# A change to a kernel

A Trainium2 kernel in raw Bass. Each change is traced through the code before it is run; then its result is given, and at the end why.

## The inputs

From the reference program:

~~~python
D_MODEL = 1024
BATCH = 1
SEQ = 1024
DEPTH = 2
DEC_BATCH = 8
DEC_SEQ = 1
PAST_LEN = 8192
PAGE_SIZE = 128
CONV_W = 4
D_RG = D_MODEL
RG_HEADS = 8
RG_BW = D_RG // RG_HEADS
RG_C = 8.0
D_ML = D_MODEL
ML_HEADS = 4
ML_DH = D_ML // ML_HEADS
D_RET = D_MODEL
RET_HEADS = 4
RET_DH = D_RET // RET_HEADS
N_BRANCH = 3
CHUNK = 128
ROPE_BASE = 10000.0
EPS = 1e-6
IN_SPLITS = (D_RG, D_RG, D_ML, D_ML, D_RET, D_RET, D_RET, D_RET, N_BRANCH * D_MODEL)
D_IN = 2 * D_RG + 2 * D_ML + 4 * D_RET + N_BRANCH * D_MODEL
kernel_name = 'hybrid_rglru_mlstm_retention_step'
~~~

The reference program's inputs, by name, type and shape:

~~~text
x_prompt: float32 [1, 1024, 1024]
x_sample: float32 [8, 1, 1024]
c_prompt: float32 [1, 1024]
c_sample: float32 [8, 1024]
state_rg_h: float32 [2, 8, 1024]
state_rg_conv: float32 [2, 8, 3, 1024]
state_ml_C: float32 [2, 8, 4, 256, 256]
state_ml_n: float32 [2, 8, 4, 256]
state_ml_m: float32 [2, 8, 4]
state_ml_conv: float32 [2, 8, 3, 1024]
state_ret_S: float32 [2, 8, 4, 256, 256]
w_ada: float32 [2, 1024, 3072]
b_ada: float32 [2, 3072]
norm_pre: float32 [2, 1024]
norm_post: float32 [2, 1024]
w_in: float32 [2, 1024, 11264]
rg_conv_w: float32 [2, 4, 1024]
rg_conv_b: float32 [2, 1024]
rg_w_a: float32 [2, 8, 128, 128]
rg_b_a: float32 [2, 1024]
rg_w_x: float32 [2, 8, 128, 128]
rg_b_x: float32 [2, 1024]
rg_lambda: float32 [2, 1024]
ml_conv_w: float32 [2, 4, 1024]
ml_conv_b: float32 [2, 1024]
ml_w_q: float32 [2, 4, 256, 256]
ml_w_k: float32 [2, 4, 256, 256]
ml_w_v: float32 [2, 4, 256, 256]
ml_w_if: float32 [2, 3072, 8]
ml_b_if: float32 [2, 8]
ml_skip: float32 [2, 1024]
ml_gn: float32 [2, 1024]
ret_gn: float32 [2, 1024]
w_out: float32 [2, 1024, 1024]
~~~

## The kernel

This version passes the check below. Parts that the changes do not touch are left out, as marked.

~~~python
from contextlib import ExitStack
import numpy as np
import concourse.bass as bass
from concourse import mybir
F32 = mybir.dt.float32
F32R = mybir.dt.float32r
ACT = mybir.ActivationFunctionType
ALU = mybir.AluOpType
P = 128
DEPTH, D, SEQ, NB = 2, 1024, 1024, 8
T = SEQ + NB
KT = D // P
NG, GW = 3, T // 3
HEADS, DH, CONV = 4, 256, 4
CH, NC = 128, SEQ // 128
EPS = 1e-6
# ... lines 17 to 24 stand in the diff
_o = 0
for _n, _w in (("b_ada", 24), ("norm_pre", 8), ("norm_post", 8), ("rg_conv_w", 32), ("rg_conv_b", 8),
# ... lines 27 to 31 left out
CR, CD = 8, 64
DMA_CREDIT = ("xsp0", "xsp1", "cs_st0", "cs_st1", "st_out")
N_PROJ = 3 * (NIN + NOUT)
# ... lines 35 to 46 left out
def build(nc, io):
    with ExitStack() as ctx:
        def sb(name, shape, dt=F32):
            return ctx.enter_context(nc.sbuf_tensor(name, shape, dt))
# ... lines 51 to 57 left out
        uH = sb("uH", [P, KT, T], F32R)
        uL = sb("uL", [P, KT, T], F32R)
        xm = sb("xm", [P, KT, T])
        wraw = [sb(f"wraw{s}", [P, KT * P]) for s in range(2)]
        wH = [sb(f"wH{s}", [P, KT, P], F32R) for s in range(2)]
        wL = [sb(f"wL{s}", [P, KT, P], F32R) for s in range(2)]
# ... lines 64 to 71 stand in the diff
        nsp = sb("nsp", [P, 2, KT])
        rcs = sb("rcs", [P, KT, 3, NB])
        mcs = sb("mcs", [P, KT, 3, NB])
        rcsn = sb("rcsn", [P, KT, 3, NB])
        mcsn = sb("mcsn", [P, KT, 3, NB])
# ... lines 77 to 83 left out
        mc = sb("mc", [4, 10])
        mcols = sb("mcols", [4, 3, NC])
        exr = sb("exr", [4, 4, NB])
        smx = sb("smx", [4, 4, NB])
# ... lines 88 to 91 left out
        fj = [sb(f"fj{s}", [P, 2, HCOL]) for s in range(2)]
# ... lines 93 to 95 left out
        sm = sb("sm", [P, 64])
# ... lines 97 to 99 left out
        W_SIZE = 15720
        work = sb("work", [P, W_SIZE])
# ... lines 102 to 107 stand in the diff
        xt = [wv(T * (5 + i), T) for i in range(2)]
        wt = [wv(12000 + 1536 * i, 1536).rearrange("p (m j i) -> p m j i", m=3, j=2) for i in range(2)]
        xj = [wv(1036 * i, 1035) for i in range(2)]
# ... lines 111 to 118 stand in the diff
        qt = wv(0, 2 * T).rearrange("p (a t) -> p a t", a=2)
        kt = wv(2 * T, 2 * T).rearrange("p (a t) -> p a t", a=2)
        vt = wv(4 * T, 2 * T).rearrange("p (a t) -> p a t", a=2)
        tg = [wv((6 + i) * T, T) for i in range(3)]
# ... lines 123 to 135 left out
        hn = wv(B1 + 2053, 257)
        wqk = wv(B1, 1024).rearrange("p (m i j) -> p m i j", m=2, i=2)
        rtmp = [wv(B1 + T * i, T) for i in range(2)]
# ... lines 139 to 157 stand in the diff
                eng.sem_inc(S[n], CD if n in DMA_CREDIT else CR)
        def settle(eng):
            eng.sem_inc(S["settled"], 1)
        def pcol(name, i, n=1):
# ... lines 162 to 169 stand in the diff
        def load_state(sp, n8, b):
            sp.wait_ge(S[f"cs_st{b % 2}"], CD + 64 * n8 + 16 * (b // 2))
            settle(sp)
            sp.wait_ge(S["hs_mm"], CR + 8 * n8 + b - 1)
            settle(sp)
            sp.dma_start(cst[b % 2][:, :, :], io["st_in"][n8, :, b]).then_inc(S[f"cs_in{b % 2}"], 16)
        @block.sync
        def _(sp):
            open_balance(sp, "sp")
            for dst, name in ((ident, "ident"), (ones, "ones"), (mask, "mask"), (rcol, "rcol"),
                              (cT, "cT")):
                sp.dma_start(dst[:], io[name]).then_inc(S["const_in"], 16)
            sp.dma_start(dret[:, :, :], io["dret"]).then_inc(S["const_in"], 16)
# ... lines 183 to 190 stand in the diff
                    sp.dma_start(dst[:], io[name][l]).then_inc(S["par_in"], 16)
                sp.dma_start(io["xkeep"], xm[:, :, :]).then_inc(S["spill"], 16)
                for h in range(HEADS):
                    sp.wait_ge(S["ab_mm"], CR + 4 * l + h - 1)
                    sp.dma_start(wt[h % 2].rearrange("p m j i -> p (m j i)"), io["wqkvT"][l, h]).then_inc(S[f"wt_in{h % 2}"], 16)
                with sp.Fori(0, KT // 2) as i:
                    for s in range(2):
                        j = 2 * i + s
                        sp.wait_ge(S["evac"], CR + evs(l, XML0 + j, 2))
# ... lines 200 to 216 stand in the diff
                sp.dma_start(io["p_conv"][l], pcn[:, :, :, :]).then_inc(S["out_st"], 16)
                for ml in (False, True):
                    with sp.Fori(0, HEADS) as h:
# ... lines 220 to 222 left out
                        if ml:
                            sp.wait_ge(S["br_done"], CR + n8)
                            sp.wait_ge(S["xsp0"], CD + 128 * (l + 1))
                            sp.wait_ge(S["xsp1"], CD + 128 * (l + 1))
# ... lines 227 to 246 left out
                for k in range(KT):
# ... lines 248 to 252 left out
                    sp.dma_start(xt[k % 2], io["xkeep"][:, k, :]).then_inc(S[f"xt_in{k % 2}"], 16)
                sp.wait_ge(S["out_st"], 96 * (l + 1))
                sp.wait_ge(S["st_out"], CD + 48 * 8 * (l + 1))
                for s in range(2):
                    sp.wait_ge(S[f"cs_st{s}"], CD + 64 * 8 * (l + 1))
                sp.sem_inc(S["sdone"], 1)
            sp.wait_ge(S["ldone"], CR + DEPTH)
            for k in range(KT):
                sp.dma_start(io["y"][k], xm[:, k, :]).then_inc(S["x_in"], 16)
            sp.wait_ge(S["x_in"], 48 * KT)
# ... lines 263 to 274 stand in the diff
                    pool.tensor_scalar(wH[s][:, :, :], raw, 1.0, 1.0, ALU.mult, ALU.mult).then_inc(S["hi_done"], 1)
                    pool.wait_ge(S["hi_done"], CR + t + 1)
# ... lines 277 to 286 stand in the diff
            def proj_group(l, t, s, g, hi=uH, lo=uL, bank=None, lag=3):
                if g == 0:
                    pe.wait_ge(S["split"], CR + l * NT + t + 1)
                pe.wait_ge(S["evac"], CR + evs(l, t, g) - lag)
                for k in range(KT):
                    for n, (w, x) in enumerate(((wH, hi), (wL, hi), (wH, lo))):
                        mm = pe.matmul(psum[:, g if bank is None else bank, 0:GW], w[s][:, k, :], x[:, k, g * GW:(g + 1) * GW],
                                       start=(k == 0 and n == 0), stop=(k == KT - 1 and n == 2))
                mm.then_inc(S["mm"], 1)
# ... lines 296 to 331 stand in the diff
                            c = (m // 2) * 16 + i * 8
                            mm = pe.matmul(psum[:, TK, c:c + 8], wt[h % 2][:, m, jj, i * P:(i + 1) * P],
                                           wif[:, 8 * m + 2 * h + jj, :], start=(n in (0, 4)), stop=(n in (3, 5)))
                    mm.then_inc(S["ab_mm"], 1)
# ... lines 336 to 354 stand in the diff
                        for m in range(3):
                            proj(l, RG0 + 6 * i + 3 * s + m, (3 * s + m) % 2)
# ... lines 357 to 359 left out
                        if s == 0:
                            pe.wait_ge(S["rows_in"], CR + l + 1)
# ... lines 362 to 382 left out
                def stage_a(n8, c, ml):
                    cs = slice(c * CH, (c + 1) * CH)
# ... lines 385 to 398 left out
                def stage_b(n8, c, ml):
                    cs, e = slice(c * CH, (c + 1) * CH), 257 if ml else 256
# ... lines 401 to 440 left out
                    mm.then_inc(S["red_mm"], 1)
                def chunks(l, h, n8, t0, ml):
# ... lines 443 to 449 stand in the diff
                        if slot == 0 and ml:
                            for d in range(2):
# ... lines 452 to 457 left out
                        if slot >= NC:
                            if slot == NC:
                                pe.wait_ge(S["kv_out"], CR + 8 * n8 + NC)
                            sample_sum(n8, slot - NC)
                settle(pe)
                with pe.Fori(0, HEADS) as h:
                    n8 = 8 * l + h
# ... lines 465 to 471 stand in the diff
                    chunks(l, h, n8, t0 + 6, False)
                settle(pe)
                with pe.Fori(0, HEADS) as h:
                    n8 = 8 * l + 4 + h
                    t0 = ML0 + 4 * h
                    pe.wait_ge(S["selh"], CR + 4 * l + h + 1)
                    pe.wait_ge(S["ht_done"], CR + 8 * n8)
                    pe.wait_ge(S["red_out"], CR + n8)
# ... lines 480 to 486 stand in the diff
                    for n in range(12):
                        m, a, g = n // 6, (n // 3) % 2, n % 3
# ... lines 489 to 492 left out
                        mm.then_inc(S["qk_mm"], 1)
# ... lines 494 to 509 left out
                with pe.Fori(0, KT // 2) as i:
                    for s in range(2):
                        proj(l, OUT0 + 2 * i + s, s)
                    for s in range(2):
                        pe.wait_ge(S["osq"], CR + KT * l + 2 * i + s + 1)
                        for g in range(NG):
                            mm = pe.matmul(psum[:, ST + g, 0:GW], ones[:, :], tok(sq[s], g), start=False, stop=True,
                                           skip_group_check=True)
                        mm.then_inc(S["osq_used"], 1)
        @block.scalar
        def _(act):
            open_balance(act, "act")
            def activate(*args, **kw):
                made = act.activation(*args, **kw)
                act.drain()
                return made
            def evacuate(l, t, dst, func=ACT.Copy, scale=1.0, groups=(0, 1, 2)):
                for g in groups:
# ... lines 528 to 552 stand in the diff
                    activate(tmp_n[k % 2][:, 0:SEQ], tmp_n[k % 2][:, 0:SEQ], ACT.Identity, bias=ada[:, k, 0:1],
                                   scale=s1[:, k, 0:1])
                    activate(uH[:, k, :], tmp_n[k % 2], ACT.Copy).then_inc(S["uH_ready"], 1)
                act.wait_ge(S["fold_zero"], CR + l + 1)
                for h in range(HEADS):
                    act.wait_ge(S["ab_mm"], CR + 4 * l + h + 1)
                    src = psum[:, TK, 0:32].rearrange("p (a i c) -> p a i c", a=2, i=2)
                    activate(fold[:, :, 2 * h:2 * h + 2, 0:4], src[:, :, :, 0:4], ACT.Copy)
                    activate(fold[:, :, 2 * h:2 * h + 2, 32:36], src[:, :, :, 4:8], ACT.Copy).then_inc(S["ab_out"], 1)
                act.wait_ge(S["xj_pad"], CR + l + 1)
                with act.Fori(0, KT // 2) as i:
                    for s in range(2):
                        n = KT * l + 2 * i + s
                        act.wait_ge(S["gp_done"], CR + n - 1)
                        act.wait_ge(S[f"xsp{s}"], CD + 32 * (4 * l + i))
                        evacuate(l, XML0 + 2 * i + s, xj[s][:, 3:3 + T])
# ... lines 569 to 582 stand in the diff
                        n = KT * l + j
                        t = RG0 + 3 * j
# ... lines 585 to 589 left out
                        activate(rg["sz"], rg["z"], ACT.Sigmoid).then_inc(S["rg_sig"], 1)
                        for g in range(NG):
                            act.wait_ge(S["rg_mm"], CR + 3 * n + g + 1)
# ... lines 593 to 598 left out
                        activate(rg["r"], rg["a"], ACT.Square).then_inc(S["rg_sq2"], 1)
                        act.wait_ge(S["rg_fac"], CR + n + 1)
                        activate(rg["t"], rg["r"], ACT.Sqrt, scale=1.0).then_inc(S["rg_sqrt"], 1)
                for a in range(2):
                    act.wait_ge(S["tr_mm"], CR + 2 * l + a + 1)
# ... lines 604 to 609 stand in the diff
                    q, cs = n // 3, slice((n % 3) * GW, (n % 3 + 1) * GW)
                    if n == 0:
                        act.wait_ge(S["br_done"], CR + n8)
                    if n >= 3:
# ... lines 614 to 621 stand in the diff
                        if slot < NC:
                            b = slot
                            act.wait_ge(S["kv_mm"], CR + 8 * n8 + slot + 1)
# ... lines 625 to 635 stand in the diff
                            act.wait_ge(S["h_ready"], CR + 8 * n8 + c)
# ... lines 637 to 644 stand in the diff
                    n8 = 8 * l + h
                    t0 = RET0 + 10 * h
                    act.wait_ge(S["ps_mm"], CR + 8 * n8)
                    act.wait_ge(S["rg_y"], CR + KT * (l + 1))
                    for a in range(2):
                        evacuate(l, t0 + a, qt[:, a, :])
                    for a in range(2):
                        evacuate(l, t0 + 2 + a, kt[:, a, :], scale=DH ** -0.5)
# ... lines 653 to 659 stand in the diff
                with act.Fori(0, HEADS) as h:
                    n8 = 8 * l + 4 + h
# ... lines 662 to 668 stand in the diff
                        dst = (qt, kt)[n // 6][:, (n // 3) % 2, :]
                        activate(tok(dst, n % 3), psum[:, TK + n % 4, 0:GW], ACT.Copy,
                                       scale=(1.0, DH ** -0.5)[n // 6]).then_inc(S["qk_ev"], 1)
                    act.wait_ge(S["vs_mm"], CR + 4 * l + h + 1)
                    activate(qs[:, 2, :, :].rearrange("p a b -> p (a b)"), psum[:, PS, 0:16], ACT.Copy).then_inc(S["vs_out"], 1)
# ... lines 674 to 696 left out
        def _(dve):
# ... lines 698 to 704 left out
            tt, ts, stt_, cp, rec, scan, memset, bn_stats, bn_aggr, nop = map(fenced, (
# ... lines 706 to 713 left out
            def conv(x, y, name, j, state, new, pout):
# ... lines 715 to 717 left out
                for tap in (2, 1, 0):
                    stt_(y[:, 0:SEQ], x[:, tap:tap + SEQ], pcol(w, tap * KT + j), y[:, 0:SEQ], ALU.mult, ALU.add)
                    stt_(y[:, SEQ:T].unsqueeze(1), state[:, bass.ds(j, 1), tap, :], pcol(w, tap * KT + j),
                         y[:, SEQ:T].unsqueeze(1), ALU.mult, ALU.add)
                cp(new[:, bass.ds(j, 1), 0:2, :], state[:, bass.ds(j, 1), 1:3, :])
                cp(new[:, bass.ds(j, 1), 2, :], x[:, 3 + SEQ:3 + T].unsqueeze(1))
                return cp(pcn[:, pout, bass.ds(j, 1), :], x[:, SEQ:SEQ + 3].unsqueeze(1))
# ... lines 725 to 732 stand in the diff
                memset(fold, 0.0).then_inc(S["fold_zero"], 1)
                lam = pcol("rg_lambda", 0, KT)
                stt_(sm[:, 16:24], lam, -1.0, lam, ALU.mult, ALU.max).then_inc(S["lam_abs"], 1)
                dve.wait_ge(S["lam_exp"], CR + l + 1)
# ... lines 737 to 743 left out
                ts(nsp[:, 0, :], sm[:, 48:56], -RG_C, None, ALU.mult)
                ts(nsp[:, 1, :], sm[:, 48:56], RG_C, None, ALU.mult)
                dve.wait_ge(S["sq_used"], CR + KT * (l + 1))
# ... lines 747 to 753 stand in the diff
                tt(gpo[:, :, :], ada[:, 2 * KT:, :], pcol("norm_post", 0, KT).unsqueeze(2).to_broadcast([P, KT, 10]),
                   ALU.mult).then_inc(S["ada_ready"], 1)
                def low(k):
                    dve.wait_ge(S["uH_ready"], CR + 2 * KT * l + k + 1)
                    tt(uL[:, k, :], tmp_n[k % 2], uH[:, k, :].bitcast(F32), ALU.subtract).then_inc(S["plane_ready"], 1)
                for k in range(KT):
# ... lines 760 to 762 left out
                    tt(t_[:, SEQ:T], t_[:, SEQ:T], ada[:, k, 1:9], ALU.add).then_inc(S["tmp_ready"], 1)
# ... lines 764 to 771 left out
                with dve.Fori(0, KT // 2) as i:
                    for s in range(2):
                        j = 2 * i + s
                        n = KT * l + j
                        dve.wait_ge(S["gp_done"], CR + n - 1)
                        dve.wait_ge(S[f"xsp{s}"], CD + 32 * (4 * l + i))
                        cp(fj[s][:, :, :].unsqueeze(2), fold[:, :, bass.ds(j, 1), :])
                        dve.wait_ge(S["evac"], CR + evs(l, XML0 + j, 2))
                        conv(xj[s], yj[s], "ml", j, mcs, mcsn, 1).then_inc(S["conv_done"], 1)
                        dve.wait_ge(S["sig_done"], CR + n + 1)
# ... lines 782 to 790 stand in the diff
                ts(R[3], R[2], 2.0, None, ALU.add)
                rec(R[3], R[3])
                tt(R[3], R[2], R[3], ALU.mult)
# ... lines 794 to 796 left out
                cs = [slice(c * CH, (c + 1) * CH) for c in range(NC)]
# ... lines 798 to 809 left out
                tt(exr[:, 0, :], mc[:, 0:NC], R[9][:, CH - 1:SEQ:CH], ALU.subtract)
                tt(smx[:, 0, :], R[6][:, SEQ:T], mm0[:, :], ALU.add)
                tt(smx[:, 1, :], smx[:, 0, :], R0[:, SEQ:T], ALU.max)
# ... lines 813 to 820 stand in the diff
                        j = 2 * i + s
                        n = KT * l + j
                        dve.wait_ge(S["evac"], CR + evs(l, RG0 + 3 * j, 2))
                        dve.wait_ge(S["rg_mm"], CR + 3 * n)
# ... lines 825 to 838 left out
                def chunks(l, h, n8, t0, ml):
                    e = 257 if ml else 256
                    for slot in range(NC + 2):
                        if slot < NC:
                            sample_value(n8, slot)
                        if slot < NC:
                            c = slot
                            dve.wait_ge(S["kv_out"], CR + 8 * n8 + c + 1)
                            dve.wait_ge(S["ps_mm"], CR + 8 * n8 + c - 1)
# ... lines 848 to 851 left out
                            ts(vw[c % 2][:, 0:e], vtok[c % 2][:, 0:e], w, None, ALU.mult).then_inc(S["vw_done"], 1)
                            dve.wait_ge(S["st_mm"], CR + 8 * n8 + c + 1)
                            if ml:
                                tt(sd[c % 2], psum[:, ST, 0:CH], dm[:, c * CH:(c + 1) * CH], ALU.mult).then_inc(S["sd_done"], 1)
# ... lines 856 to 861 stand in the diff
                            dec = bc[:, bass.ds(h, 1), 0, c] if ml else rcol[:, bass.ds(8 + h, 1)]
# ... lines 863 to 869 left out
                            dve.wait_ge(S["ht_mm"], CR + 8 * n8 + c)
                            tt(hn[:, 0:e], inter[:, 0:e], psum[:, PN1, 0:e], ALU.add).then_inc(S["h_ready"], 1)
# ... lines 872 to 878 left out
                            ts(sm[:, 12:13], sm[:, 7:8], sm[:, 11:12] if ml else EPS, None, ALU.add).then_inc(S["var_ready"], 1)
                        if slot >= 2:
                            c = slot - 2
                            dve.wait_ge(S["ht_mm"], CR + 8 * n8 + c + 1)
                            for a in range(2):
# ... lines 884 to 886 left out
                                    o = stt_(dst, src, pcol("ml_gn", 2 * h + a), xc2[:, a, c * CH:(c + 1) * CH], ALU.mult, ALU.add)
# ... lines 888 to 900 stand in the diff
                            sample_norm(l, h, n8, ml)
                def gate_mul(l, n8, t0, n):
                    cs = slice((n % 3) * GW, (n % 3 + 1) * GW)
                    dve.wait_ge(S["evac"], CR + evs(l, t0 + n // 3, n % 3))
                    x = tg[n // 6][:, cs]
                    tt(x, x, tg[2][:, cs], ALU.mult).then_inc(S["g_mul"], 1)
# ... lines 907 to 955 left out
                with dve.Fori(0, HEADS) as h:
                    n8 = 8 * l + h
                    t0 = RET0 + 10 * h
                    dve.wait_ge(S["rope_in"], 16 * (l + 1))
                    dve.wait_ge(S["st_out"], CD + 48 * n8)
                    for q, x in ((1, qt), (3, kt)):
                        dve.wait_ge(S["evac"], CR + evs(l, t0 + q, 2))
# ... lines 963 to 969 left out
                    cp(qs[:, 1, :, :], kt[:, :, SEQ:T])
                    dve.wait_ge(S["evac"], CR + evs(l, t0 + 5, 2))
# ... lines 972 to 978 stand in the diff
                settle(dve)
                with dve.Fori(0, HEADS) as h:
                    n8 = 8 * l + 4 + h
                    hh = 4 * l + h
                    t0 = ML0 + 4 * h
                    cp(selh[:, :], ident[0:4, bass.ds(h, 1)].to_broadcast([4, P])).then_inc(S["selh"], 1)
                    dve.wait_ge(S["dm_mm"], CR + hh + 1)
# ... lines 986 to 1002 left out
                    tt(qs[:, 2, :, :], qs[:, 2, :, :], w8, ALU.mult)
# ... lines 1004 to 1010 stand in the diff
                for k in range(KT):
                    dve.wait_ge(S["uH_ready"], CR + 2 * KT * l + KT + k + 1)
                    tt(uL[:, k, :], xm[:, k, :], uH[:, k, :].bitcast(F32), ALU.subtract).then_inc(S["plane_ready"], 1)
                dve.wait_ge(S["osq_used"], CR + KT * (l + 1))
                ts(rs.rearrange("p (g t) -> p g t", g=NG), psum[:, ST:ST + NG, 0:GW], 1.0 / D, EPS, ALU.mult, ALU.add).then_inc(S["ors_var"], 1)
# ... lines 1016 to 1025 left out
_OUTS = {
# ... lines 1027 to 1031 left out
_SCRATCH = {"xkeep": (P, KT, T), "xml_d": (KT, P, T), "xc_d": (KT, P, T)}
# ... lines 1033 to 1052 left out
def layouts(a):
    c = np.ascontiguousarray
# ... lines 1055 to 1061 stand in the diff
    o["xp"] = c(a["x_prompt"][0].T.reshape(KT, P, SEQ))
    o["xs"] = c(a["x_sample"][:, 0].T.reshape(KT, P, NB))
    cT = np.zeros((P, KT, 10), np.float32)
    cT[:, :, 0] = a["c_prompt"][0].reshape(KT, P).T
# ... lines 1066 to 1071 stand in the diff
    bif[:, 0:4, 0], bif[:, 32:36, 0] = a["ml_b_if"][:, 0:4], a["ml_b_if"][:, 4:8]
    o["bif"] = bif
# ... lines 1074 to 1087 left out
def kernel(**inputs):
# ... lines 1089 to 1092 left out
    io = {n: nc.dram_tensor("in_" + n, x.shape, mybir.dt.from_np(x.dtype), kind="ExternalInput").ap() for n, x in arrays.items()}
    io |= {n: nc.dram_tensor("out_" + n, s, F32, kind="ExternalOutput").ap() for n, s in _OUTS.items()}
    io |= {n: nc.dram_tensor("tmp_" + n, s, F32, kind="Internal").ap() for n, s in _SCRATCH.items()}
# ... lines 1096 to 1112 left out
~~~

## The check

Each version is built for the chip and then run in the instruction-level simulator with its race detector on. The run must end, and the outputs must be finite and agree with the reference within bounds. A version can fail by a data race, a semaphore race, a deadlock, NaN or inf, wrong values, a read of memory that it has not written, or a refusal by the build. The simulator fills memory that was never written with NaN and refuses most reads of bytes that still belong to an earlier tile. The race detector takes semaphore waits and drains, with what follows from them, as order. Queue order serves between TensorE's matmuls and transposes, except in the row-tile case below; on another engine it does not order a compute instruction's write after an earlier compute instruction's read, whatever the distance. It also counts as data races, when nothing orders them, two engines on one PSUM bank and 32-partition quadrant, reads included; two matmuls from different row tiles of one tiling mode into one bank and quadrant; and two Pool instructions in which different Q7 cores both read or both write the same 16 partitions, the cores being counted from each operand's start partition. A wait on an engine's compute instruction covers its earlier compute instructions. Most reads of SBUF or PSUM bytes last written under another tensor's name are refused, padding included.

## Change 1, to the kernel above

~~~diff
--- before.py
+++ after.py
@@ -17,8 +17,8 @@
 RG_C = 8.0
 PAST = 8192
 NADA, NIN, NOUT = 3 * KT, 11 * KT, KT
-NT = NADA + NIN + NOUT
-XML0, RG0, RET0, ML0, OUT0 = 24, 32, 56, 96, 112
+NT = NIN + NOUT
+XML0, RG0, RET0, ML0, OUT0 = 0, 8, 32, 72, 88
 HCOL = 36
 LOG1P_TERMS = [1.0 / n for n in (15, 13, 11, 9, 7, 5, 3)]
 PAR = {}
@@ -64,8 +64,6 @@
         par = sb("par", [P, NPAR])
         wif = sb("wif", [P, 24, 8])
         cT = sb("cT", [P, KT, 10])
-        cH = sb("cH", [P, KT, 10], F32R)
-        cL = sb("cL", [P, KT, 10], F32R)
         ada = sb("ada", [P, NADA, 10])
         s1 = sb("s1", [P, KT, 10])
         gpo = sb("gpo", [P, KT, 10])
@@ -102,6 +100,8 @@
         def wv(off, n):
             assert off + n <= W_SIZE
             return work[:, off:off + n]
+        wada = [wv(o, KT * P) for o in (0, T, 7 * T, 8 * T, 9 * T)] + [wraw[0][:, :]]
+        NWA = len(wada)
         tmp_n = [wv(T * i, T) for i in range(2)]
         sq = [wv(T * (2 + i), T) for i in range(2)]
         rs = wv(T * 4, T)
@@ -111,8 +111,9 @@
         yj = [wv(2072 + T * i, T) for i in range(2)]
         sg = [wv(2072 + T * (2 + i), T) for i in range(2)]
         fold = wv(11000, 576).rearrange("p (m k c) -> p m k c", m=2, k=KT)
-        row = [work[0:4, T * i:T * i + T] for i in range(12)]
-        stk = wv(T * 12, SEQ)
+        ROW0 = 1036 + 9 * T
+        row = [work[0:4, ROW0 + T * i:ROW0 + T * i + T] for i in range(3)] + [xm[0:4, k, :] for k in range(1, KT)]
+        stk = wv(ROW0 + 3 * T, SEQ)
         rgx = wv(0, 1035)
         rg = {n: wv(1036 + T * i, T) for i, n in enumerate(("xc", "r", "i", "a", "t", "z", "sz", "sg", "h"))}
         rgw = [wv(14500 + 256 * i, 256).rearrange("p (m j) -> p m j", m=2) for i in range(2)]
@@ -139,19 +140,19 @@
         psum = ctx.enter_context(nc.psum_tensor("psum", [P, 8, 512], F32))
         TK, ST, PN1, PN2, PS = 3, 4, 5, 6, 7
         own = {
-            "pe": "mm sq_used ab_mm gp_done tr_mm bc_mm rg_mm kv_mm st_mm num_mm ps_mm ht_mm qk_mm dm_mm vs_mm "
+            "pe": "mm ada_mm sq_used ab_mm gp_done tr_mm bc_mm rg_mm kv_mm st_mm num_mm ps_mm ht_mm qk_mm dm_mm vs_mm "
                   "vb_mm hs_mm red_mm osq_used",
-            "act": "evac cH_done ada_out sqr rs_sqrt uH_ready wif_ready ab_out sig_done rows_in row_exp lam_exp "
+            "act": "evac ada_out sqr rs_sqrt uH_ready wif_ready ab_out sig_done rows_in row_exp lam_exp "
                    "tr_out exr_exp bc_out rg_sig rg_ev rg_sq2 rg_sqrt kv_out in_done qk_ev vs_out "
                    "dm_exp cs_dec sq_done red_sqrt osq ors_sqrt",
-            "dve": "cL_done ada_ready rs_var tmp_ready plane_ready zeroed xj_pad conv_done xc_ready row_abs lam_abs "
+            "dve": "ada_ready rs_var tmp_ready plane_ready zeroed xj_pad conv_done xc_ready row_abs lam_abs "
                    "stk_ready rg_xc rg_fac rg_y rope_done stt vw_done sd_done h_ready var_ready hn_ready ht_done "
                    "fold_zero g_mul br_done selh dm_arg dm_done dg_done cs_new red_in red_out ors_var xnew ldone",
             "pool": "hi_done split",
             "sp": "xsp0 xsp1 cs_st0 cs_st1 st_out sdone",
         }
         S = {n: sem(n) for names in own.values() for n in names.split()}
-        for n in "settled const_in x_in par_in wraw0 wraw1 wt_in0 wt_in1 rgw_in0 rgw_in1 rope_in ml_in cs_in0 cs_in1 xt_in0 xt_in1 spill out_st".split():
+        for n in "settled ada_in0 ada_in1 ada_in2 ada_in3 ada_in4 ada_in5 const_in x_in par_in wraw0 wraw1 wt_in0 wt_in1 rgw_in0 rgw_in1 rope_in ml_in cs_in0 cs_in1 xt_in0 xt_in1 spill out_st".split():
             S[n] = sem(n)
         def open_balance(eng, who):
             for n in own[who].split():
@@ -162,8 +163,10 @@
             return par[:, bass.ds(PAR[name][0] + i, n)]
         def tok(ap, g):
             return ap[:, g * GW:(g + 1) * GW]
+        def gate_bank(n):
+            return n if n < 3 else n % 2
         def evs(l, t, g):
-            return l * N_PROJ + 3 * (t - NADA) + g + 1
+            return l * N_PROJ + 3 * t + g + 1
         def mms(l, t, g):
             return (l * NT + t) * 3 + g + 1
         block = ctx.enter_context(nc.Block())
@@ -183,8 +186,15 @@
             for k in range(KT):
                 sp.dma_start(xm[:, k, 0:SEQ], io["xp"][k]).then_inc(S["x_in"], 16)
                 sp.dma_start(xm[:, k, SEQ:T], io["xs"][k]).then_inc(S["x_in"], 16)
-            sp.wait_ge(S["x_in"], 32 * KT)
             with sp.Fori(0, DEPTH) as l:
+                sp.wait_ge(S["mm"], CR + 3 * NT * l)
+                settle(sp)
+                with sp.Fori(0, NADA // NWA) as i:
+                    for s in range(NWA):
+                        sp.wait_ge(S["ada_mm"], CR + NADA * l + NWA * i + s - 5)
+                        settle(sp)
+                        sp.dma_start(wada[s], io["wada"][NADA * l + NWA * i + s]).then_inc(S[f"ada_in{s}"], 16)
+                sp.wait_ge(S["x_in"], 32 * KT)
                 sp.wait_ge(S["ldone"], CR + l)
                 for dst, name in ((par, "par"), (wif, "wif"), (rcs, "rcs"), (mcs, "mcs"), (rh0, "rh0"),
                                   (mn0, "mn0"), (mm0, "mm0"), (bifp, "bif")):
@@ -200,17 +210,16 @@
                         sp.dma_start(io["xml_d"][j], xj[s][:, 3:3 + T]).then_inc(S[f"xsp{s}"], 16)
                         sp.wait_ge(S["xc_ready"], CR + KT * l + j + 1)
                         sp.dma_start(io["xc_d"][j], yj[s]).then_inc(S[f"xsp{s}"], 16)
-                sp.wait_ge(S["stk_ready"], CR + l + 1)
-                settle(sp)
-                sp.dma_start(io["p_m"][l], mc[:, NC:NC + 1]).then_inc(S["out_st"], 16)
-                sp.dma_start(io["s_m"][l], smx[:, 1, :]).then_inc(S["out_st"], 16)
-                sp.dma_start(io["s_mconv"][l], mcsn[:, :, :, :]).then_inc(S["out_st"], 16)
                 with sp.Fori(0, KT // 2) as i:
                     for s in range(2):
                         j = 2 * i + s
                         sp.wait_ge(S["rg_mm"], CR + 3 * (KT * l + j - 1))
                         sp.dma_start(rgw[s].rearrange("p m j -> p (m j)"), io["rgw"][l, j]).then_inc(S[f"rgw_in{s}"], 16)
                 sp.wait_ge(S["rg_y"], CR + KT * l + KT)
+                settle(sp)
+                sp.dma_start(io["p_m"][l], mc[:, NC:NC + 1]).then_inc(S["out_st"], 16)
+                sp.dma_start(io["s_m"][l], smx[:, 1, :]).then_inc(S["out_st"], 16)
+                sp.dma_start(io["s_mconv"][l], mcsn[:, :, :, :]).then_inc(S["out_st"], 16)
                 sp.dma_start(rope[:, :, :], io["rope"]).then_inc(S["rope_in"], 16)
                 sp.dma_start(io["rg_h"][l], rhn[:, :, :]).then_inc(S["out_st"], 16)
                 sp.dma_start(io["s_rconv"][l], rcsn[:, :, :, :]).then_inc(S["out_st"], 16)
@@ -263,12 +272,10 @@
         @block.gpsimd
         def _(pool):
             open_balance(pool, "pool")
-            for s in range(2):
-                pool.dma_start(wraw[s][:, :], io["wall"][s]).then_inc(S[f"wraw{s}"], 16)
-            def split_pair(i, more):
+            def split_pair(l, i, more):
                 for s in range(2):
-                    t = 2 * i + s
-                    pool.wait_ge(S[f"wraw{s}"], 16 * i + 16)
+                    t = NT * l + 2 * i + s
+                    pool.wait_ge(S[f"wraw{s}"], 16 * (NT // 2 * l + i) + 16)
                     pool.wait_ge(S["mm"], CR + 3 * t - 3)
                     raw = wraw[s][:, :].rearrange("p (k m) -> p k m", k=KT)
                     settle(pool)
@@ -277,10 +284,16 @@
                     pool.tensor_tensor(wL[s][:, :, :], raw, wH[s][:, :, :].bitcast(F32), ALU.subtract).then_inc(S["split"], 1)
                     if more:
                         pool.wait_ge(S["split"], CR + t + 1)
+                        settle(pool)
                         pool.dma_start(wraw[s][:, :], io["wall"][t + 2]).then_inc(S[f"wraw{s}"], 16)
-            with pool.Fori(0, DEPTH * NT // 2 - 1) as i:
-                split_pair(i, True)
-            split_pair(DEPTH * NT // 2 - 1, False)
+            with pool.Fori(0, DEPTH) as l:
+                pool.wait_ge(S["ada_mm"], CR + NADA * (l + 1))
+                settle(pool)
+                for s in range(2):
+                    pool.dma_start(wraw[s][:, :], io["wall"][NT * l + s]).then_inc(S[f"wraw{s}"], 16)
+                with pool.Fori(0, NT // 2 - 1) as i:
+                    split_pair(l, i, True)
+                split_pair(l, NT // 2 - 1, False)
         @block.tensor
         def _(pe):
             open_balance(pe, "pe")
@@ -296,36 +309,42 @@
             def proj(l, t, s, lag=3):
                 for g in range(NG):
                     proj_group(l, t, s, g, lag=lag)
+            def proj_rising(l, t, first):
+                pe.wait_ge(S["split"], CR + l * NT + t + 1)
+                pe.wait_ge(S["evac"], CR + evs(l, t, 0) - 1)
+                for k in range(KT):
+                    pe.wait_ge(S["plane_ready"], CR + first + k + 1)
+                    for g in range(NG):
+                        for n, (w, x) in enumerate(((wH, uH), (wL, uH), (wH, uL))):
+                            mm = pe.matmul(psum[:, g, 0:GW], w[0][:, k, :], x[:, k, g * GW:(g + 1) * GW],
+                                           start=(k == 0 and n == 0), stop=(k == KT - 1 and n == 2))
+                        if k == KT - 1:
+                            mm.then_inc(S["mm"], 1)
             def gate_group(l, t0, n):
-                proj_group(l, t0 + n // 3, (n // 3) % 2, n % 3, bank=n % 2, lag=2)
+                proj_group(l, t0 + n // 3, (n // 3) % 2, n % 3, bank=gate_bank(n), lag=3 if n == 2 else 2)
             pe.wait_ge(S["const_in"], 96)
-            pe.wait_ge(S["cL_done"], CR + 1)
             pe.wait_ge(S["zeroed"], CR + 1)
             settle(pe)
             with pe.Fori(0, DEPTH) as l:
+                with pe.Fori(0, NADA // NWA) as i:
+                    pe.wait_ge(S["ada_out"], CR + NADA // NWA * l + i)
+                    for s in range(NWA):
+                        pe.wait_ge(S[f"ada_in{s}"], 16 * (NADA // NWA * l + i) + 16)
+                        for k in range(KT):
+                            mm = pe.matmul(psum[:, TK, 10 * s:10 * s + 10], wada[s][:, k * P:(k + 1) * P], cT[:, k, :],
+                                           start=(k == 0), stop=(k == KT - 1))
+                        mm.then_inc(S["ada_mm"], 1)
                 for k in range(KT):
                     pe.wait_ge(S["sqr"], CR + KT * l + k + 1)
                     for g in range(NG):
                         mm = pe.matmul(psum[:, g, 0:GW], ones[:, :], tok(sq[k % 2], g), start=(k == 0), stop=(k == KT - 1))
                     mm.then_inc(S["sq_used"], 1)
-                settle(pe)
-                with pe.Fori(0, NADA // 2) as i:
-                    for s in range(2):
-                        pe.wait_ge(S["split"], CR + l * NT + 2 * i + s + 1)
-                        if s == 0:
-                            pe.wait_ge(S["ada_out"], CR + NADA // 2 * l + i)
-                        for k in range(KT):
-                            for n, (w, x) in enumerate(((wH, cH), (wL, cH), (wH, cL))):
-                                mm = pe.matmul(psum[:, TK, 10 * s:10 * s + 10], w[s][:, k, :], x[:, k, :],
-                                               start=(k == 0 and n == 0), stop=(k == KT - 1 and n == 2))
-                            if k in (2, 5, 7):
-                                mm.then_inc(S["mm"], 1)
                 pe.wait_ge(S["wif_ready"], CR + l + 1)
                 for h in range(HEADS):
                     pe.wait_ge(S[f"wt_in{h % 2}"], 32 * l + 16 * (h // 2) + 16)
                     pe.wait_ge(S["ab_out"], CR + 4 * l + h)
                     if h == 0:
-                        pe.wait_ge(S["ada_out"], CR + NADA // 2 * (l + 1))
+                        pe.wait_ge(S["ada_out"], CR + NADA // NWA * (l + 1))
                     for i in range(2):
                         for n in range(6):
                             m, jj = n // 2, n % 2
@@ -336,19 +355,23 @@
                 for g in range(NG):
                     pe.matmul(psum[0:HCOL, ST + g, 0:GW], zf[:, :], ones[:, 0:1].to_broadcast([P, GW]), start=True,
                               stop=False, skip_group_check=True)
-                pe.wait_ge(S["plane_ready"], CR + 2 * KT * l + KT)
+                def gate_sums(n, s):
+                    pe.wait_ge(S["xc_ready"], CR + n + 1)
+                    for g in range(NG):
+                        pe.matmul(psum[0:HCOL, ST + g, 0:GW], fj[s][:, 0, :], tok(yj[s], g), start=False, stop=False,
+                                  skip_group_check=True)
+                        mm = pe.matmul(psum[0:HCOL, ST + g, 0:GW], fj[s][:, 1, :], xj[s][:, 3 + g * GW:3 + (g + 1) * GW],
+                                       start=False, stop=True, skip_group_check=True)
+                    mm.then_inc(S["gp_done"], 1)
+                proj_rising(l, XML0, 2 * KT * l)
                 settle(pe)
-                with pe.Fori(0, KT // 2) as i:
+                with pe.Fori(0, KT // 2 - 1) as i:
                     for s in range(2):
-                        proj(l, XML0 + 2 * i + s, s)
-                    for s in range(2):
-                        pe.wait_ge(S["xc_ready"], CR + KT * l + 2 * i + s + 1)
-                        for g in range(NG):
-                            pe.matmul(psum[0:HCOL, ST + g, 0:GW], fj[s][:, 0, :], tok(yj[s], g), start=False, stop=False,
-                                      skip_group_check=True)
-                            mm = pe.matmul(psum[0:HCOL, ST + g, 0:GW], fj[s][:, 1, :], xj[s][:, 3 + g * GW:3 + (g + 1) * GW],
-                                           start=False, stop=True, skip_group_check=True)
-                        mm.then_inc(S["gp_done"], 1)
+                        proj(l, XML0 + 2 * i + s + 1, 1 - s)
+                        gate_sums(KT * l + 2 * i + s, s)
+                proj(l, XML0 + KT - 1, 1)
+                gate_sums(KT * l + KT - 2, 0)
+                gate_sums(KT * l + KT - 1, 1)
                 settle(pe)
                 with pe.Fori(0, KT // 2) as i:
                     for s in range(2):
@@ -443,7 +466,8 @@
                     for slot in range(NC + 2):
                         if slot < NC:
                             stage_a(n8, slot, ml)
-                        gate_group(l, t0, slot + 2)
+                        if slot <= NC:
+                            gate_group(l, t0, slot + 3)
                         if 1 <= slot <= NC:
                             stage_b(n8, slot - 1, ml)
                             sample_query(n8, slot - 1)
@@ -465,7 +489,7 @@
                     t0 = RET0 + 10 * h
                     for m in range(6):
                         proj(l, t0 + m, m % 2, lag=2 if m == 0 else 3)
-                    for n in range(2):
+                    for n in range(3):
                         gate_group(l, t0 + 6, n)
                     pe.wait_ge(S["rope_done"], CR + n8 + 1)
                     pe.wait_ge(S["evac"], CR + evs(l, t0 + 5, 2))
@@ -480,7 +504,7 @@
                     for a in range(2):
                         mm = pe.matmul(psum[:, TK + a, 0:512], selh[:, :], nmrow[:, 512 * a:512 * a + 512], start=True, stop=True)
                     mm.then_inc(S["dm_mm"], 1)
-                    for n in range(2):
+                    for n in range(3):
                         gate_group(l, t0, n)
                     pe.wait_ge(S["ml_in"], 96 * (4 * l + h) + 96)
                     pe.wait_ge(S["dm_arg"], CR + 4 * l + h + 1)
@@ -528,25 +552,25 @@
                     act.wait_ge(S["mm"], CR + mms(l, t, g))
                     activate(dst[:, g * GW:(g + 1) * GW], psum[:, g, 0:GW], func, scale=scale).then_inc(S["evac"], 1)
             act.wait_ge(S["const_in"], 96)
-            activate(cH[:, :, :], cT[:, :, :], ACT.Copy).then_inc(S["cH_done"], 1)
-            act.wait_ge(S["x_in"], 32 * KT)
             with act.Fori(0, DEPTH) as l:
+                with act.Fori(0, NADA // NWA) as i:
+                    act.wait_ge(S["ada_mm"], CR + NADA * l + NWA * i + NWA)
+                    settle(act)
+                    activate(ada[:, bass.ds(NWA * i, NWA), :], psum[:, TK, 0:10 * NWA].rearrange("p (a c) -> p a c", a=NWA),
+                                   ACT.Copy).then_inc(S["ada_out"], 1)
+                act.wait_ge(S["x_in"], 32 * KT)
+                for k in range(KT):
+                    act.wait_ge(S["xnew"], CR + KT * l + k + 1 - KT)
+                    act.wait_ge(S["sq_used"], CR + KT * l + k - 1)
+                    activate(sq[k % 2], xm[:, k, :], ACT.Square).then_inc(S["sqr"], 1)
                 act.wait_ge(S["ldone"], CR + l)
                 act.wait_ge(S["sdone"], CR + l)
-                for k in range(KT):
-                    act.wait_ge(S["sq_used"], CR + KT * l + k - 1)
-                    activate(sq[k % 2], xm[:, k, :], ACT.Square).then_inc(S["sqr"], 1)
                 act.wait_ge(S["par_in"], 128 * (l + 1))
                 activate(wif[:, 8:16, :], wif[:, 8:16, :], ACT.Copy, scale=DH ** -0.5).then_inc(S["wif_ready"], 1)
                 act.wait_ge(S["lam_abs"], CR + l + 1)
                 activate(sm[:, 16:24], sm[:, 16:24], ACT.Exp, scale=-1.0).then_inc(S["lam_exp"], 1)
                 act.wait_ge(S["rs_var"], CR + l + 1)
                 activate(rs, rs, ACT.Sqrt).then_inc(S["rs_sqrt"], 1)
-                with act.Fori(0, NADA // 2) as i:
-                    act.wait_ge(S["mm"], CR + mms(l, 2 * i + 1, 2))
-                    settle(act)
-                    activate(ada[:, bass.ds(2 * i, 2), :], psum[:, TK, 0:20].rearrange("p (a c) -> p a c", a=2),
-                                   ACT.Copy).then_inc(S["ada_out"], 1)
                 act.wait_ge(S["ada_ready"], CR + l + 1)
                 for k in range(KT):
                     act.wait_ge(S["tmp_ready"], CR + KT * l + k + 1)
@@ -569,14 +593,12 @@
                         act.wait_ge(S["conv_done"], CR + n + 1)
                         activate(sg[s], yj[s], ACT.Sigmoid).then_inc(S["sig_done"], 1)
                 act.wait_ge(S["gp_done"], CR + KT * (l + 1))
-                for s in range(2):
-                    act.wait_ge(S[f"xsp{s}"], CD + 128 * (l + 1))
-                activate(work[0:HCOL, 0:T].rearrange("p (g t) -> p g t", g=NG), psum[0:HCOL, ST:ST + NG, 0:GW],
+                activate(work[0:HCOL, ROW0:ROW0 + T].rearrange("p (g t) -> p g t", g=NG), psum[0:HCOL, ST:ST + NG, 0:GW],
                                ACT.Identity, bias=bifp[:, 0:1]).then_inc(S["rows_in"], 1)
                 act.wait_ge(S["row_abs"], CR + l + 1)
                 activate(row[2], row[2], ACT.Exp, scale=-1.0).then_inc(S["row_exp"], 1)
-                act.wait_ge(S["stk_ready"], CR + l + 1)
-                activate(exr[:, :, :], exr[:, :, :], ACT.Exp).then_inc(S["exr_exp"], 1)
+                for s in range(2):
+                    act.wait_ge(S[f"xsp{s}"], CD + 128 * (l + 1))
                 with act.Fori(0, KT // 2) as i:
                     for s in range(2):
                         j = 2 * i + s
@@ -604,6 +626,8 @@
                     src = psum[:, TK, 0:512].rearrange("p (c q x) -> p c q x", c=4, q=4)
                     activate(ucol[:, 4 * a:4 * a + 4, 0, :], src[:, :, 0, 0:4], ACT.Copy)
                     activate(ucol[:, 4 * a:4 * a + 4, 1:4, :], src[:, :, 1:4, 0:4], ACT.Exp).then_inc(S["tr_out"], 1)
+                act.wait_ge(S["stk_ready"], CR + l + 1)
+                activate(exr[:, :, :], exr[:, :, :], ACT.Exp).then_inc(S["exr_exp"], 1)
                 act.wait_ge(S["bc_mm"], CR + l + 1)
                 activate(bc[:, :, :, :].rearrange("p h a b -> p (h a b)"), psum[:, PN1, 0:128], ACT.Copy).then_inc(S["bc_out"], 1)
                 def gate_out(l, n8, t0, n):
@@ -614,8 +638,8 @@
                         act.wait_ge(S["g_mul"], CR + 12 * n8 + n - 2)
                     act.wait_ge(S["mm"], CR + mms(l, t0 + q, n % 3))
                     if q % 2 == 0:
-                        activate(tg[q // 2][:, cs], psum[:, n % 2, 0:GW], ACT.Copy)
-                    activate(tg[2][:, cs], psum[:, n % 2, 0:GW], ACT.Sigmoid).then_inc(S["evac"], 1)
+                        activate(tg[q // 2][:, cs], psum[:, gate_bank(n), 0:GW], ACT.Copy)
+                    activate(tg[2][:, cs], psum[:, gate_bank(n), 0:GW], ACT.Sigmoid).then_inc(S["evac"], 1)
                 def chunks(l, h, n8, t0, ml):
                     e = 257 if ml else 256
                     for slot in range(NC + 2):
@@ -625,11 +649,16 @@
                             act.wait_ge(S["ps_mm"], CR + 8 * n8 + slot - 1)
                             activate(ktok[slot % 2], psum[:, TK, 0:256], ACT.Copy)
                             activate(vtok[slot % 2][:, 0:256], psum[:, TK, 256:512], ACT.Copy).then_inc(S["kv_out"], 1)
+                        if slot >= 2:
+                            act.wait_ge(S["var_ready"], CR + 8 * n8 + slot - 1)
+                            activate(sm[:, 13:14], sm[:, 12:13], ACT.Sqrt).then_inc(S["sq_done"], 1)
+                        if slot < NC:
                             act.wait_ge(S[f"cs_in{b % 2}"], 64 * n8 + 16 * (b // 2) + 16)
                             settle(act)
                             sc = bc[:, bass.ds(h, 1), 1, b] if ml else rcol[:, bass.ds(12 + h, 1)]
                             activate(cst[b % 2][:, :, :], cst[b % 2][:, :, :], ACT.Copy, scale=sc).then_inc(S["cs_dec"], 1)
-                        gate_out(l, n8, t0, slot + 2)
+                        if slot <= NC:
+                            gate_out(l, n8, t0, slot + 3)
                         if 1 <= slot <= NC:
                             c = slot - 1
                             act.wait_ge(S["num_mm"], CR + 8 * n8 + c + 1)
@@ -637,8 +666,6 @@
                             sc = ucol[:, c, 1, bass.ds(h, 1)] if ml else rcol[:, bass.ds(h, 1)]
                             settle(act)
                             activate(inter[:, 0:e], psum[:, PN2, 0:e], ACT.Copy, scale=sc).then_inc(S["in_done"], 1)
-                            act.wait_ge(S["var_ready"], CR + 8 * n8 + c + 1)
-                            activate(sm[:, 13:14], sm[:, 12:13], ACT.Sqrt).then_inc(S["sq_done"], 1)
                     act.wait_ge(S["red_out"], CR + n8 + 1)
                     activate(sm2[:, 3, 8:16], sm2[:, 3, 0:8], ACT.Sqrt).then_inc(S["red_sqrt"], 1)
                 with act.Fori(0, HEADS) as h:
@@ -653,7 +680,7 @@
                     act.wait_ge(S["br_done"], CR + n8)
                     for a in range(2):
                         evacuate(l, t0 + 4 + a, vt[:, a, :])
-                    for n in range(2):
+                    for n in range(3):
                         gate_out(l, n8, t0 + 6, n)
                     act.wait_ge(S["rope_done"], CR + n8 + 1)
                     chunks(l, h, n8, t0 + 6, False)
@@ -662,7 +689,7 @@
                     t0 = ML0 + 4 * h
                     act.wait_ge(S["dm_arg"], CR + 4 * l + h + 1)
                     activate(dm, dm, ACT.Exp).then_inc(S["dm_exp"], 1)
-                    for n in range(2):
+                    for n in range(3):
                         gate_out(l, n8, t0, n)
                     for n in range(12):
                         act.wait_ge(S["qk_mm"], CR + 12 * (4 * l + h) + n + 1)
@@ -725,8 +752,6 @@
             memset(zf[:, :], 0.0)
             memset(mc[:, 0:1], 0.0)
             memset(work[0:P, 0:1], 0.0).then_inc(S["zeroed"], 1)
-            dve.wait_ge(S["cH_done"], CR + 1)
-            tt(cL[:, :, :], cT[:, :, :], cH[:, :, :].bitcast(F32), ALU.subtract).then_inc(S["cL_done"], 1)
             with dve.Fori(0, DEPTH) as l:
                 dve.wait_ge(S["sdone"], CR + l)
                 dve.wait_ge(S["par_in"], 128 * (l + 1))
@@ -747,7 +772,7 @@
                 ts(rs.rearrange("p (g t) -> p g t", g=NG), psum[:, 0:NG, 0:GW], 1.0 / D, EPS, ALU.mult, ALU.add).then_inc(S["rs_var"], 1)
                 dve.wait_ge(S["rs_sqrt"], CR + l + 1)
                 rec(rs, rs)
-                dve.wait_ge(S["ada_out"], CR + NADA // 2 * (l + 1))
+                dve.wait_ge(S["ada_out"], CR + NADA // NWA * (l + 1))
                 tt(ada[:, :, :], ada[:, :, :], pcol("b_ada", 0, NADA).unsqueeze(2).to_broadcast([P, NADA, 10]), ALU.add)
                 stt_(s1[:, :, :], ada[:, KT:2 * KT, :], 1.0, pcol("norm_pre", 0, KT).unsqueeze(2).to_broadcast([P, KT, 10]),
                      ALU.add, ALU.mult)
@@ -782,9 +807,10 @@
                         tt(yj[s], yj[s], sg[s], ALU.mult).then_inc(S["xc_ready"], 1)
                 dve.wait_ge(S["rows_in"], CR + l + 1)
                 R = row
-                R0 = work[0:4, 0:T]
+                R0 = row[0]
+                dve.wait_ge(S["spill"], 16 * (l + 1))
                 memset(stk, 0.0)
-                cp(R[1], work[32:36, 0:T])
+                cp(R[1], work[32:36, ROW0:ROW0 + T])
                 stt_(R[2], R[1], -1.0, R[1], ALU.mult, ALU.max).then_inc(S["row_abs"], 1)
                 ts(R[6], R[1], 0.0, None, ALU.min)
                 dve.wait_ge(S["row_exp"], CR + l + 1)
@@ -813,8 +839,9 @@
                 tt(exr[:, 1, :], smx[:, 0, :], smx[:, 1, :], ALU.subtract)
                 tt(exr[:, 2, :], R0[:, SEQ:T], smx[:, 1, :], ALU.subtract)
                 ts(exr[:, 3, :], smx[:, 1, :], -1.0, None, ALU.mult).then_inc(S["stk_ready"], 1)
+                for s in range(2):
+                    dve.wait_ge(S[f"xsp{s}"], CD + 128 * (l + 1))
                 memset(rgx[:, 0:3], 0.0)
-                dve.wait_ge(S["spill"], 16 * (l + 1))
                 settle(dve)
                 with dve.Fori(0, KT // 2) as i:
                     for s in range(2):
@@ -856,6 +883,10 @@
                             else:
                                 tt(sd[c % 2].unsqueeze(1), psum[:, ST, 0:CH].unsqueeze(1), dret[:, bass.ds(h, 1), :],
                                    ALU.mult).then_inc(S["sd_done"], 1)
+                        if slot >= 2:
+                            dve.wait_ge(S["sq_done"], CR + 8 * n8 + slot - 1)
+                            rec(sm[:, 14:15], sm[:, 13:14])
+                            ts(hn[:, 0:256], hn[:, 0:256], sm[:, 6:7], sm[:, 14:15], ALU.subtract, ALU.mult).then_inc(S["hn_ready"], 1)
                         if 1 <= slot <= NC:
                             c = slot - 1
                             dve.wait_ge(S["ps_mm"], CR + 8 * n8 + c + 1)
@@ -888,13 +919,10 @@
                                 else:
                                     o = ts(dst, src, pcol("ret_gn", 2 * h + a), None, ALU.mult)
                             o.then_inc(S["ht_done"], 1)
-                        gate_mul(l, n8, t0, slot + 2)
+                        if slot <= NC:
+                            gate_mul(l, n8, t0, slot + 3)
                         if slot < NC:
                             sample_update(n8, slot)
-                        if 1 <= slot <= NC:
-                            dve.wait_ge(S["sq_done"], CR + 8 * n8 + slot)
-                            rec(sm[:, 14:15], sm[:, 13:14])
-                            ts(hn[:, 0:256], hn[:, 0:256], sm[:, 6:7], sm[:, 14:15], ALU.subtract, ALU.mult).then_inc(S["hn_ready"], 1)
                         if slot == NC:
                             sample_heads(l, h, n8, ml)
                         if slot == NC + 1:
@@ -972,7 +1000,7 @@
                     cp(qs[:, 2, :, :], vt[:, :, SEQ:T])
                     memset(st, 0.0).then_inc(S["stt"], 1)
                     nop().then_inc(S["rope_done"], 1)
-                    for n in range(2):
+                    for n in range(3):
                         gate_mul(l, n8, t0 + 6, n)
                     chunks(l, h, n8, t0 + 6, False)
                     merge(l, h, n8)
@@ -1004,7 +1032,7 @@
                     tt(mnn[:, :, :], mnn[:, :, :], nn3, ALU.add)
                     tt(nn3, mnn[:, :, :], qs[:, 0, :, :], ALU.mult)
                     nop().then_inc(S["rope_done"], 1)
-                    for n in range(2):
+                    for n in range(3):
                         gate_mul(l, n8, t0, n)
                     chunks(l, h, n8, t0, True)
                     merge(l, h, n8)
@@ -1055,7 +1083,7 @@
     chan = lambda x: c(np.moveaxis(x.reshape(x.shape[:-1] + (KT, P)), -1, 1))
     tiles = lambda w: w.reshape(DEPTH, KT, P, -1, P).transpose(0, 3, 2, 1, 4)
     win = tiles(a["w_in"])[:, weight_order()]
-    wall = np.concatenate([tiles(a["w_ada"]), win, tiles(a["w_out"])], 1).reshape(DEPTH * NT, P, KT * P)
+    wall = np.concatenate([win, tiles(a["w_out"])], 1).reshape(DEPTH * NT, P, KT * P)
     b_ada = a["b_ada"].reshape(DEPTH, NADA, P).transpose(0, 2, 1)
     par = np.concatenate([b_ada if n == "b_ada" else chan(a[n]).reshape(DEPTH, P, -1) for n in PAR], 2)
     o = dict(tables())
@@ -1066,6 +1094,7 @@
     cT[:, :, 1:9] = a["c_sample"].reshape(NB, KT, P).transpose(2, 1, 0)
     o["cT"] = cT
     o["wall"] = c(wall)
+    o["wada"] = c(tiles(a["w_ada"]).reshape(DEPTH * NADA, P, KT * P))
     o["par"] = c(par)
     o["wif"] = c(a["ml_w_if"].reshape(DEPTH, 24, P, 8).transpose(0, 2, 1, 3))
     bif = np.zeros((DEPTH, HCOL, 1), np.float32)
~~~

### Trace

1. Hunks in order.
   - NT falls to NIN+NOUT = 96 and the tile bases move to 0, 8, 32, 72, 88.
   - cH and cL go.
   - `wada` appears: six 1024-column buffers, five views of `work` at 0, T, 7T, 8T, 9T plus wraw[0].
   - Rows move to ROW0 = 1036+9T = 10324 and into xm[0:4, 1..7]; stk moves to ROW0+3T = 13420.
   - Semaphores ada_mm and ada_in0..5 arrive, cH_done and cL_done go; `gate_bank` is new and evs drops NADA.
   - SP: ada loads open each layer, the x_in wait moves after them, and the p_m/s_m/s_mconv stores move after rg_y.
   - Pool: weight prefetch becomes per layer, gated by ada_mm.
   - PE: ada matmuls use fp32 directly, `proj_rising` is new, gate sums lag one projection, and three gate groups lead.
   - ACT: ada evacuation comes first, the squares wait on xnew, exr moves, and the var/sqrt step moves a slot later.
   - DVE: cL goes, the spill wait moves, xsp waits are added, hn normalisation moves a slot later, and gates lead by three.
   - Host: wada is split from wall.

2. Tile arithmetic. NIN = 88 and NOUT = 8, so OUT0 = 88 and NT = 96. ML0 = 72 plus 16 gives 88. evs(l,t,g) = l·288+3t+g+1 agrees with N_PROJ = 288. mms uses NT = 96, so mm rises by 288 per layer, and the ada matmuls no longer touch mm. The counts agree.

3. Ada buffer recycling. SP waits `ada_mm >= CR + NADA*l + NWA*i + s - 5`. For i=1, s=0 that is CR+1: tile 0, the previous user of wada[0], is finished. For i=3, s=5 it is CR+18, so tile 17 is finished, the previous user of slot 5. PE waits `ada_in{s}` at 16·(4l+i)+16, one DMA per count. Each buffer has its own semaphore, so no count can be filled by another buffer's DMA. PE waits ada_out for the preceding group before rewriting TK; the 60 columns fit one bank. This part is in order.

4. What orders the first write into wada[0] = work[:, 0:1024]? At l=0, SP runs open_balance, issues the constant DMAs and the x DMAs, then `sp.wait_ge(S["mm"], CR + 3 * NT * l)`, which is mm >= 8. Those 8 come from PE's `open_balance(pe, "pe")`, before any PE wait. Next `ada_mm >= 8 - 5 = 3` is met by the same balance. Then SP issues `sp.dma_start(wada[s], ...)` into columns 0..1023 of all partitions.

5. Who else writes those columns at the start? DVE keeps `memset(work[0:P, 0:1], 0.0).then_inc(S["zeroed"], 1)`, which covers column 0 in all 128 partitions, the first column of wada[0]. Its zeroed count is waited on by PE: `pe.wait_ge(S["zeroed"], CR + 1)`. Does that pass to SP? PE's wait comes after its balance increments, and SP's two waits need only the balance. The first SP wait that needs a real ada_mm increment is s=0 of i=1 (CR+1), long after wada[0] was first issued. At i=0, s=5 the target is just CR.

6. Could another SP wait precede it? The SP body is printed from `open_balance(sp, "sp")` through the constant loads, dret and the x loads to the layer loop. `settle(sp)` only increments settled, which orders nothing after DVE. The old `sp.wait_ge(S["x_in"], 32 * KT)` stood before the loop, and it too was a DMA count. DVE's memset depends on none of these DMAs in the printed lines, and a fence on DVE drains only DVE. Thus the DMA write and the memset write of work column 0 are unordered. Previously the first use of work after the memset, in other columns, was later and on engines tied to other waits. If the memset landed after the DMA, a weight column would be zeroed; in practice it probably lands first, but nothing says so. The Trainium skill's overview says engines run in parallel and synchronise only through semaphores.

7. Remaining places: pool. `split_pair` waits `wraw` at 16·(48l+i)+16. Each layer makes two opening loads plus 94 more, so 48 per buffer. wraw[0] is reloaded after ada_mm reaches 24(l+1), when wada[5] is no longer read. This agrees.

8. Projection and gate sums. proj_rising uses slot 0 for tile 0; the loop runs proj(1) in slot 1, sums 0, proj(2) in slot 0, sums 1. The tail runs proj(7), sums 6, sums 7. ACT's evacuation of tile n wants gp_done for n-2, which PE issues before proj(n) finishes the following demand. No cycle.

9. Gate banks: n=0,1,2 take banks 0,1,2; n=3 takes 1, n=4 takes 0. n=3 with lag 2 waits evacuation through n=1, the former user of bank 1; n=4 through n=2 covers bank 0. In the retention heads n=2 with lag 3 waits through the projection group that last used bank 2. These close.

10. Rows. rg ends at 10324, exactly ROW0. stk ends at 14444, below rgw at 14500, so early rgw loads miss it. Rows in xm follow `dve.wait_ge(S["spill"], ...)`. fold, overlapped by rows, has been copied into fj before gp_done. Row indices above 9 would be in left-out lines.

11. Chunk reorder. At slot 2 ACT waits var_ready at 8·n8+1, set by DVE in slot 1; DVE then waits sq_done at the same count, set before ACT needs DVE's slot 2 work. The order is consistent. Whether left-out xnew code touches tmp_n beside layer 1's ada loads is not shown.

12. Weighing: the arithmetic, banks and handshakes close, but the first ada load overlaps the opening memset of work column 0 with no chain between SP and DVE. That is independent of schedule for a detector that takes only waits and drains as order, and it is met at the very start. The forecast is a data race between the DMA into wada[0] and the DVE memset.

Verdict before the run: it fails with a data race (chance of passing: 14 in 100).

### Result

The version failed with a data race.

~~~text
RaceCondition: Single-core race (core 0)
WRITE(work) without proper synchronization with prior op WRITE(work) which is DVE instruction #3, but this WRITE is only synchronized with DVE instructions through #0. The current op is SDMA packets on HWDGE queue of SP (qSPDynamicHW) engines 0,1,2,3,4,5,6,7,8,9,10,11,12,13,14,15 (#22 on engine 0).
Prior Instruction I-6256 : DVE Memset out=[dt.float32@work_set:[[15720, 128], [1, 1]]] mode=Const constant=0  update:S[zeroed]++1
Current Instruction I-114 :  SP DMACopy out=[dt.float32@work_set:[[15720, 128], [1, 1024]], R64[SP_bcreg0_lo:SP_bcreg0_hi]] in=[dt.float32@in_wada_set:R[SP_tmp_112][[1024, 128], [1, 1024]], R64[SP_bcreg0_lo:SP_bcreg0_hi]] queue=qSPDynamicHW mode=Copy oob_is_err=True cce_op=AluOpType.bypass single_packet=False ant_dge_precooked=True  update:S[ada_in0]+=16
~~~

## Trying a fix

Steps 4 to 6 found it: the prior write is DVE instruction #3, the `zeroed` memset of `work` column 0; the current is I-114, the load into `wada[0]` counted by `ada_in0`. SP must wait for the memset's count, `CR + 1`, before its layer loop.

~~~diff
--- before.py
+++ after.py
@@ -187,4 +187,5 @@
                 sp.dma_start(xm[:, k, 0:SEQ], io["xp"][k]).then_inc(S["x_in"], 16)
                 sp.dma_start(xm[:, k, SEQ:T], io["xs"][k]).then_inc(S["x_in"], 16)
+            sp.wait_ge(S["zeroed"], CR + 1)
             with sp.Fori(0, DEPTH) as l:
                 sp.wait_ge(S["mm"], CR + 3 * NT * l)
~~~

The balance gives `zeroed` 8 and the memset makes it 9, so the new wait at `CR + 1` passes only after the memset and orders every ada load behind it. DVE needs nothing from SP's loop to reach the memset, so no cycle arises, and no count or space changes. The risk is a second fault that the early stop hid: layer 1's loads over `work`, the rows in `xm`, or the reordered chunk steps, which rest partly on left-out lines. Chance of passing: 75 in 100.

The patched version passed the check.

The pass confirms that the wait orders the first load behind the memset and that no second fault shows in the simulator; the patched version was not run on a chip. It cures the fault. The cause's "before its layer loop" is stricter than needed: a wait directly before the first load into `wada[0]` would give the same order. Given up is the overlap of the memset with the loads of `wada[1]` to `wada[5]`, which do not touch its bytes.

## Why change 1 failed

The rule that decides the case is the check's: two writes of the same bytes, other than between TensorE's matmuls and transposes, need a chain of waits or drains. The Trainium skill's overview also calls unsynchronised concurrent access to the same memory a real hazard. Before change 1 the printed lines show no DMA into column 0 at the start; the next writer of that column stands in left-out lines. On a chip a late memset would zero one weight column of the first tile; the 22 DMAs that SP issues first make it likely that the memset lands first (not run).

The trace in hindsight. Steps 4 and 5 decided it, and they hold. The recounts hold too: 96 tiles and 288 `mm` increments per layer, 10324 and 14444 for the rows, CR + 18 for i = 3, s = 5. Step 6's "on engines tied to other waits" rests on left-out lines, as do the row indices in step 10 and `tmp_n` in step 11. The pass of the patched version settles the last two doubts, for the simulator only. Step 6's remark is about the version before change 1, and that pass does not bear on it.

To carry over. When a change gives a DMA an earlier buffer carved from shared work space, list the start-up accesses to those bytes that conflict with it, memsets among them, and check that a chain of waits or drains orders the DMA after each. A wait that the opening credit alone can satisfy is no such link.
